# A change to a kernel

A Trainium2 kernel in Tile for eight cores. Each change is traced through the code before it is run; then its result is given, and at the end why.

## The inputs

From the reference program:

~~~python
D_MODEL = 2048
BATCH = 1
SEQ = 256
DEPTH = 1
CHUNK = 64
Q_BLOCK = 128
ATT_HEADS = 4
ATT_HEAD_DIM = 128
ATT_V_DIM = 2 * ATT_HEAD_DIM
ATT_WIDTH = ATT_HEADS * ATT_V_DIM
ROPE_THETA = 10000.0
CONV_CH = D_MODEL - ATT_WIDTH
CONV_WIDTH = 31
QK_COLS = ATT_HEADS * 2 * ATT_HEAD_DIM
IN_COLS = 2 * QK_COLS + ATT_WIDTH + 2 * CONV_CH
MIX_WIDTH = ATT_WIDTH + CONV_CH
FFN_HIDDEN = int(math.ceil(8 * D_MODEL / 3 / 256) * 256)
EPS = 1e-6
LN_EPS = 1e-5
kernel_name = "hybrid_diffattn_conformerconv_block"
_drawn_inputs = setup_float32
def setup_float32(seed: int = 0) -> dict:
    key = jax.random.key(0)
    ks = jax.random.split(key, 20)
    f32 = jnp.float32
    L = DEPTH
    d = ATT_HEAD_DIM
    nrm = lambda k, shape, s: jax.random.normal(k, shape, f32) * s
    return {
        "x": jax.random.normal(ks[0], (BATCH, SEQ, D_MODEL), f32),
        "norm1_g": 1.0 + nrm(ks[1], (L, D_MODEL), 0.02),
        "w_in": nrm(ks[2], (L, D_MODEL, IN_COLS), D_MODEL ** -0.5),
        "q_norm_g": 1.0 + nrm(ks[3], (L, d), 0.02),
        "k_norm_g": 1.0 + nrm(ks[4], (L, d), 0.02),
        "lambda_q1": nrm(ks[5], (L, d), 0.1),
        "lambda_k1": nrm(ks[6], (L, d), 0.1),
        "lambda_q2": nrm(ks[7], (L, d), 0.1),
        "lambda_k2": nrm(ks[8], (L, d), 0.1),
        "subln_g": 1.0 + nrm(ks[9], (L, ATT_V_DIM), 0.02),
        "conv_w": nrm(ks[10], (L, CONV_WIDTH, 1, CONV_CH), CONV_WIDTH ** -0.5),
        "conv_b": nrm(ks[11], (L, CONV_CH), 0.02),
        "conv_ln_g": 1.0 + nrm(ks[12], (L, CONV_CH), 0.02),
        "conv_ln_b": nrm(ks[13], (L, CONV_CH), 0.02),
        "w_out": nrm(ks[14], (L, MIX_WIDTH, D_MODEL), MIX_WIDTH ** -0.5),
        "norm2_g": 1.0 + nrm(ks[15], (L, D_MODEL), 0.02),
        "w_gate": nrm(ks[16], (L, D_MODEL, FFN_HIDDEN), D_MODEL ** -0.5),
        "w_up": nrm(ks[17], (L, D_MODEL, FFN_HIDDEN), D_MODEL ** -0.5),
        "w_down": nrm(ks[18], (L, FFN_HIDDEN, D_MODEL), FFN_HIDDEN ** -0.5),
    }
def setup_float32(seed=0):
    import zlib
    import numpy as np
    out = dict(_drawn_inputs(seed))
    spreads = {}
    factors = {'norm1_g': 2.857,
     'q_norm_g': 5.88,
     'k_norm_g': 5.66,
     'lambda_k2': 3.823,
     'subln_g': 5.333,
     'conv_b': 3.369,
     'conv_ln_g': 6.362,
     'conv_ln_b': 7.004,
     'norm2_g': 4.373}
    for name, (base, spread) in spreads.items():
        noise = np.random.default_rng([zlib.crc32(name.encode()), seed]).standard_normal(out[name].shape)
        drawn = base * np.exp(spread * noise) if base else spread * noise
        out[name] = __import__('jax').numpy.asarray(drawn.astype(out[name].dtype))
    for name, factor in factors.items():
        out[name] = (out[name] * factor).astype(out[name].dtype)
    return out
def setup_inputs():
    return {k: jnp.asarray(v).astype(jnp.bfloat16) for k, v in setup_float32(0).items()}
~~~

## The kernel

This version passes the check below.

~~~python
import numpy as np
import concourse.bass as bass
from concourse import mybir
BF = mybir.dt.bfloat16
F32 = mybir.dt.float32
ALU = mybir.AluOpType
ACTF = mybir.ActivationFunctionType
AX = mybir.AxisListType
S8 = ("core_a", "core_b", "hbm")
NT = 31
EPS = 1e-6
LN_EPS = 1e-5
def input_shard_spec():
    return {
        "conv_w": (None, None, None, S8),
        "conv_b": (None, S8),
        "conv_ln_g": (None, S8),
        "conv_ln_b": (None, S8),
        "w_out": (None, None, S8),
        "norm2_g": (None, S8),
        "w_gate": (None, None, S8),
        "w_up": (None, None, S8),
        "w_down": (None, S8, None),
    }
def _tables():
    d = 128
    inv = 10000.0 ** (-np.arange(0, d, 2, dtype=np.float32) / d)
    ang = np.arange(256, dtype=np.float32)[:, None] * inv[None, :].astype(np.float32)
    cos, sin = np.cos(ang), np.sin(ang)
    cs = np.concatenate([cos, sin], axis=1).astype(np.float32)
    eye = np.eye(128, dtype=np.float32)
    fold = np.concatenate([np.eye(64), np.eye(64)], axis=0).astype(np.float32)
    ab = np.zeros((128, 2), np.float32)
    ab[:64, 0] = 1.0
    ab[64:, 1] = -1.0
    f16 = np.zeros((128, 160), np.float32)
    f16[np.arange(128), 32 + np.arange(128) % 16] = 1.0
    blob = np.concatenate([eye, fold, ab], axis=1).astype(np.float32)
    mask = np.zeros((2, 128, 64), np.float32)
    mask[0, 0, :] = -1e30
    return cs, blob, mask.reshape(256, 64), eye, f16
def kernel(tc, ins, outs):
    nc = tc.nc
    cs_np, blob_np, mask_np, eye_np, f16_np = _tables()
    cs_d = nc.inline_tensor(cs_np, name="cs_tab")
    blob_d = nc.inline_tensor(blob_np, name="blob_tab")
    mask_d = nc.inline_tensor(mask_np, name="mask_tab")
    eye_d = nc.inline_tensor(eye_np, name="eye_tab")
    f16_d = nc.inline_tensor(f16_np, name="f16_tab")
    with (
        tc.sbuf_pool(name="sb", bufs=1) as sb,
        tc.sbuf_pool(name="wk", bufs=2) as wk,
        tc.psum_pool(name="ps", bufs=2) as ps,
    ):
        _body(tc, nc, ins, outs, sb, wk, ps, cs_d, blob_d, mask_d, eye_d, f16_d)
def _body(tc, nc, ins, outs, sb, wk, ps, cs_d, blob_d, mask_d, eye_d, f16_d):
    A = nc.scalar
    V = nc.vector
    G = nc.gpsimd
    T = nc.tensor
    x = ins["x"]
    ET = mybir.EngineType
    def pj(shape, dt=F32):
        return ps.tile(shape, dt, tag="pj", bufs=3, name="pj")
    def sm(shape, dt=F32):
        return ps.tile(shape, dt, tag="sm", bufs=3, name="sm")
    def tp(shape, dt=F32):
        return ps.tile(shape, dt, tag="tp", bufs=2, name="tp")
    def after(inst, other):
        tc.add_manual_dep(
            inst.ins,
            other.ins.name,
            mybir.DependencyInfo(mybir.DependencyClass.Sync, mybir.DependencyReason.DATA),
            reason="pace",
        )
    CH = [(h, c * 512, 512) for h in range(2) for c in range(4)][:-1] + [(1, 1536, 256), (1, 1792, 256)]
    lnR = [sb.tile([8, 256], F32, name=f"lnR{h}") for h in range(2)]
    rU = [sb.tile([128, 8, 128], BF, name=f"rU{h}") for h in range(2)]
    rA = [sb.tile([128, 8, 2, 64], BF, name=f"rA{h}") for h in range(2)]
    hgR = [sb.tile([128, 8, 2, 128], BF, name=f"hgR{h}") for h in range(2)]
    h2R = [sb.tile([8, 128], F32, name=f"h2R{h}") for h in range(2)]
    hres = sb.tile([48, 8, 256], F32, name="hres")
    eR = [sb.tile([128, n], BF, name=f"eR{i}") for i, (_, _, n) in enumerate(CH)]
    oR = [sb.tile([128, n], BF, name=f"oR{i}") for i, (_, _, n) in enumerate(CH)]
    recv = lnR + rU + rA + hgR + h2R + [hres] + eR + oR
    A.preload_act_table_set("natural_log_exp_and_others")
    pid = nc.sync.partition_id()
    par = pid % 2
    hd = pid // 2
    pidv = V.partition_id()
    parv = pidv % 2
    with tc.collective(
        replica_groups=[list(range(8))], shared_outs=[r[:] for r in recv], sems=len(recv) + 1
    ) as cc, tc.manual_schedule():
        sems = list(cc.sems)
        si = [0]
        def send(dst, src, **pat):
            s = sems[si[0]]
            si[0] += 1
            inc = cc.remote_dma_broadcast_einops(dst, src, remote_sem=s, **pat)
            cc.wait_inc(s, inc, acquire=[dst])
        def allgather(dst, src, pat):
            send(dst[:], src, repeat=pat)
        identb = sb.tile([128, 128], BF, name="identb")
        G.memset(identb[:], 0.0)
        G.affine_select(
            out=identb[:], in_=identb[:], compare_op=ALU.not_equal, fill=1.0, base=0, pattern=[[-1, 128]], channel_multiplier=1
        )
        onesb = sb.tile([128, 128], BF, name="onesb")
        onesf = sb.tile([128, 128], F32, name="onesf")
        V.memset(onesb[:], 1.0)
        V.memset(onesf[:], 1.0)
        onesm = sb.tile([8, 128], F32, name="onesm")
        V.memset(onesm[:], 1.0 / 1024)
        uT = sb.tile([128, 286], BF, name="uT")
        V.memset(uT[:, 0:30], 0.0)
        qTp = sb.tile([128, 2, 2, 128], F32, name="qTp")
        V.memset(qTp[:], 0.0)
        epsc = sb.tile([128, 2], F32, name="epsc")
        V.memset(epsc[:, 0:1], EPS)
        V.memset(epsc[:, 1:2], LN_EPS)
        e6 = epsc[:, 0:1]
        e5 = epsc[:, 1:2]
        act = sb.tile([128, 6, 256], BF, name="act")
        V.memset(act[64:128, 5, :], 0.0)
        w_in = ins["w_in"]
        xr = [sb.tile([128, 2048], BF, name=f"xr{h}", tag="x4", bufs=2) for h in range(2)]
        vt1 = sb.tile([16, 128], BF, name="vt1")
        vtA = sb.tile([34, 128], BF, name="vtA")
        vtB = sb.tile([8, 128], BF, name="vtB")
        blob = sb.tile([128, 194], F32, name="blob")
        f16 = sb.tile([128, 160], F32, name="f16")
        gqb = sb.tile([128, 128], BF, name="gqb")
        gkb = sb.tile([128, 128], BF, name="gkb")
        csk = sb.tile([128, 2, 128], F32, name="csk")
        csq = sb.tile([128, 128], F32, name="csq")
        sel = sb.tile([128, 64], F32, name="sel")
        maskf = sb.tile([128, 64], F32, name="maskf")
        xs = sb.tile([128, 2, 256], BF, name="xs")
        def wslice(k0, k1, off, n):
            return w_in[0, k0 * 128 : k1 * 128, bass.ds(off, n)].rearrange("(k p) n -> p k n", p=128)
        def w8(nm):
            return sb.tile([128, 16, 256], BF, name=nm, tag="w8", bufs=4)
        wgg = w8("wgg")
        wk_ = w8("wk_")
        wq = w8("wq")
        wv = w8("wv")
        def load_w(wt, off):
            r = []
            for kh in range(2):
                r.append(
                    nc.sync.dma_start(
                        out=wt[:, kh * 8 : kh * 8 + 8, :], in_=wslice(kh * 8, kh * 8 + 8, hd * 256 + off, 256)
                    )
                )
            return r
        sd = nc.sync.dma_start
        sd(out=vt1[:], in_=ins["norm1_g"][0, :].rearrange("(a b) -> a b", b=128))
        for hf in range(2):
            for c in range(2):
                sd(
                    out=xr[hf][:, c * 1024 : (c + 1) * 1024],
                    in_=x[0, hf * 128 : (hf + 1) * 128, c * 1024 : (c + 1) * 1024],
                )
        G.dma_start(out=vtA[0:31, :], in_=ins["conv_w"][0, :, 0, :])
        G.dma_start(out=vtA[31:32, :], in_=ins["conv_b"][:, :])
        G.dma_start(out=vtA[32:33, :], in_=ins["conv_ln_g"][:, :])
        G.dma_start(out=vtA[33:34, :], in_=ins["conv_ln_b"][:, :])
        for i, n in enumerate(("lambda_q1", "lambda_q2", "lambda_k1", "lambda_k2")):
            G.dma_start(out=vtB[4 + i : 5 + i, :], in_=ins[n][:, :])
        load_w(wk_, 1024)
        A.dma_start(out=gkb[:], in_=ins["k_norm_g"][0, :].partition_broadcast(128))
        A.dma_start(out=csk[:], in_=cs_d[:, :].rearrange("(h p) c -> p h c", p=128))
        A.dma_start(out=vtB[0:2, :], in_=ins["norm2_g"][0, :].rearrange("(a b) -> a b", b=128))
        A.dma_start(out=vtB[2:4, :], in_=ins["subln_g"][0, :].rearrange("(a b) -> a b", b=128))
        for q in range(2):
            sd(out=csq[q * 64 : q * 64 + 64, :], in_=cs_d[bass.ds(par * 64 + 128 * q, 64), :])
        sd(out=gqb[:], in_=ins["q_norm_g"][0, :].partition_broadcast(128))
        load_w(wq, 0)
        sd(out=sel[:], in_=eye_d[:, bass.ds(par * 64, 64)])
        sd(out=blob[:], in_=blob_d[:, :])
        for kh in range(2):
            for g in range(2):
                sd(
                    out=wgg[:, kh * 8 : kh * 8 + 8, g * 128 : g * 128 + 128],
                    in_=wslice(kh * 8, kh * 8 + 8, pid * 128 + (3072 + 1024 * g), 128),
                )
        sd(out=maskf[:], in_=mask_d[bass.ds(par * 128, 128), :])
        paced = load_w(wv, 2048)
        sd(out=f16[:], in_=f16_d[:, :])
        sd(out=xs[:], in_=x[0, :, bass.ds(pid * 256, 256)].rearrange("(h p) n -> p h n", p=128))
        def pace(i):
            if len(paced) >= 4:
                after(i, paced[-4])
            paced.append(i)
        wo = sb.tile([128, 16, 256], BF, name="wo")
        for q in (2, 3, 0, 1):
            pace(
                nc.sync.dma_start(
                    out=wo[:, q * 4 : q * 4 + 4, :],
                    in_=ins["w_out"][0, q * 512 : q * 512 + 512, :].rearrange("(k p) n -> p k n", p=128),
                )
            )
        xh = sb.tile([128, 16, 256], BF, name="xh", tag="x8", bufs=2)
        xl = sb.tile([128, 16, 256], BF, name="xl", tag="x8", bufs=2)
        wgu = {}
        GC = (0, 256, 448)
        def load_gu(gi):
            c0 = GC[gi]
            for g, n in enumerate(("w_gate", "w_up")):
                t = sb.tile([128, 16, 256], BF, name=f"wgu{gi}{g}", **({"tag": ("w8b", "x8")[gi - 1], "bufs": 2} if gi else {}))
                for q in range(4):
                    pace(
                        nc.sync.dma_start(
                            out=t[:, q * 4 : q * 4 + 4, :],
                            in_=ins[n][0, q * 512 : q * 512 + 512, c0 : c0 + 256].rearrange("(k p) n -> p k n", p=128),
                        )
                    )
                wgu[gi, g] = t
        wd = []
        wd2 = [None]
        def load_wd(js):
            for j in js:
                m = 64 if j == 5 else 128
                if j % 2 == 0:
                    wd2[0] = sb.tile([128, 2, 2048], BF, name=f"wd{j}", tag="w8", bufs=4)
                t = wd2[0][:, j % 2, :]
                for c in range(2):
                    pace(
                        nc.sync.dma_start(
                            out=t[0:m, c * 1024 : c * 1024 + 1024],
                            in_=ins["w_down"][0, j * 128 : j * 128 + m, c * 1024 : c * 1024 + 1024],
                        )
                    )
                wd.append(t)
        load_gu(0)
        identf = blob[:, 0:128]
        foldJ = blob[:, 128:192]
        g1p = sm([128, 16], BF)
        T.transpose(g1p[:], vt1[:], identb[0:16, 0:16])
        g1 = sb.tile([128, 16], F32, name="g1")
        V.tensor_copy(g1[:], g1p[:])
        ms1 = sb.tile([128, 2], F32, name="ms1")
        rs1 = sb.tile([128, 2], F32, name="rs1")
        epk = sb.tile([128, 2], F32, name="epk")
        def rows_of(hf):
            return slice(hf * 128, hf * 128 + 128)
        def xt_chunk(hf, c):
            rows = rows_of(hf)
            kb = slice(c * 4, c * 4 + 4)
            p = tp([128, 4, 128], BF)
            for i in range(4):
                T.transpose(p[:, i, :], xr[hf][:, (c * 4 + i) * 128 : (c * 4 + i + 1) * 128], identb[:])
            t = wk.tile([128, 4, 128], F32, name="xt", tag="xt", bufs=5)
            V.tensor_tensor(t[:], p[:], g1[:, kb].unsqueeze(2).to_broadcast([128, 4, 128]), op=ALU.mult)
            A.activation(xh[:, kb, rows], t[:], ACTF.Copy)
            return lambda e: e.tensor_tensor(xl[:, kb, rows], t[:], xh[:, kb, rows], op=ALU.subtract)
        dg = sb.tile([128, NT, 128], BF, name="dg")
        def msq(hf):
            junk = dg[:, 0:16, :].rearrange("p a b -> p (a b)")
            A.activation(junk, xr[hf][:], ACTF.Square, accum_out=ms1[:, hf : hf + 1])
            lns = wk.tile([128, 1], F32, name="lns", tag="lns")
            A.activation(lns[:], ms1[:, hf : hf + 1], ACTF.Ln, bias=e6, scale=1.0 / 2048)
            A.activation(rs1[:, hf : hf + 1], lns[:], ACTF.Exp, scale=-0.5)
        bg = []
        def fill(us):
            while bg and us > 0:
                try:
                    us -= next(bg[0])
                except StopIteration:
                    bg.pop(0)
        def drain(g):
            for _ in g:
                pass
        Ck = sb.tile([128, 2, 128], F32, name="Ck")
        Sk = sb.tile([128, 2, 128], F32, name="Sk")
        Cq = sb.tile([128, 128], F32, name="Cq")
        Sq = sb.tile([128, 128], F32, name="Sq")
        kT = sb.tile([128, 2, 256], F32, name="kT")
        vv = [sb.tile([128, 256], BF, name=f"vv{h}") for h in range(2)]
        pg = {}
        def g_gagg(hf):
            p = pj([128, 256])
            pg[hf] = p
            for kb in range(16):
                T.matmul(p[:], lhsT=xh[:, kb, rows_of(hf)], rhs=wgg[:, kb, :], start=kb == 0, stop=kb == 15)
                yield 0.134
        def normrope(p, ep, C, S):
            ss = wk.tile([128, 2], F32, name="ss", tag="ss")
            jk = wk.tile([128, 128], BF, name="jk", tag="jk")
            for c in range(2):
                A.activation(jk[:], p[:, c * 128 : c * 128 + 128], ACTF.Square, accum_out=ss[:, c : c + 1])
            rs = wk.tile([128, 2], F32, name="rsx", tag="rsx")
            A.activation(rs[:], ss[:], ACTF.Ln, bias=ep, scale=1.0 / 128)
            A.activation(rs[:], rs[:], ACTF.Exp, scale=-0.5)
            pv = p[:].rearrange("p (c d) -> p c d", c=2)
            t1 = wk.tile([128, 2, 128], F32, name="t1", tag="t1")
            t2 = wk.tile([128, 2, 128], F32, name="t2", tag="t2")
            V.tensor_tensor(t1[:], pv, C.unsqueeze(1).to_broadcast([128, 2, 128]), op=ALU.mult)
            V.tensor_tensor(t2[:, :, 0:64], pv[:, :, 64:128], S[:, 0:64].unsqueeze(1).to_broadcast([128, 2, 64]), op=ALU.mult)
            V.tensor_tensor(t2[:, :, 64:128], pv[:, :, 0:64], S[:, 64:128].unsqueeze(1).to_broadcast([128, 2, 64]), op=ALU.mult)
            V.tensor_tensor(t1[:], t1[:], t2[:], op=ALU.add)
            V.tensor_tensor(t1[:], t1[:], rs[:].unsqueeze(2).to_broadcast([128, 2, 128]), op=ALU.mult)
            return t1
        tr = {}
        def g_k(hf):
            p = pj([128, 256])
            for i in range(32):
                kb = i % 16
                xx = xh[:, kb, rows_of(hf)] if i < 16 else xl[:, kb, rows_of(hf)]
                T.matmul(p[:], lhsT=xx, rhs=wk_[:, kb, :], start=i == 0, stop=i == 31)
                yield 0.134
            tr["k", hf] = normrope(p, epk[:, hf : hf + 1], Ck[:, hf, :], Sk[:, hf, :])
        def k_T(hf):
            pt = sm([128, 2, 128])
            for c in range(2):
                T.transpose(pt[:, c, :], tr["k", hf][:, c, :], identf)
            V.tensor_copy(kT[:, :, rows_of(hf)], pt[:])
        def g_q():
            p = pj([128, 256])
            for i in range(32):
                kb = i % 16
                xx = xqh[:, kb, :] if i < 16 else xql[:, kb, :]
                T.matmul(p[:], lhsT=xx, rhs=wq[:, kb, :], start=i == 0, stop=i == 31)
                yield 0.134
            tr["q"] = normrope(p, epq[:], Cq[:], Sq[:])
        def q_T():
            pt = sm([128, 2, 128])
            for c in range(2):
                T.transpose(pt[:, c, :], tr["q"][:, c, :], identf)
            for c in range(2):
                V.tensor_copy(qTp[:, c, :, c * 64 : c * 64 + 64], pt[:, c, :].rearrange("p (h q) -> p h q", h=2))
        def g_v(hf):
            p = pj([128, 256])
            for kb in range(16):
                T.matmul(p[:], lhsT=xh[:, kb, rows_of(hf)], rhs=wv[:, kb, :], start=kb == 0, stop=kb == 15)
                yield 0.134
            A.activation(vv[hf][:], p[:], ACTF.Copy, scale=rs1[:, hf : hf + 1])
        us_ = {}
        def sig(dst, z):
            A.activation(dst, z, ACTF.Exp, scale=-1.0)
            A.activation(dst, dst, ACTF.Ln, bias=1.0)
            A.activation(dst, dst, ACTF.Exp, scale=-1.0)
        def u_z(hf):
            z = wk.tile([128, 128], F32, name="z", tag="ta")
            V.tensor_scalar(z[:], pg[hf][:, 128:256], rs1[:, hf : hf + 1], -80.0, op0=ALU.mult, op1=ALU.max)
            e = wk.tile([128, 128], F32, name="ez", tag="ge")
            us_[hf] = (z, e)
        def u_s(hf):
            z, e = us_[hf]
            sig(e[:], z[:])
        def u_m(hf):
            u = wk.tile([128, 128], BF, name="u", tag="u")
            V.scalar_tensor_tensor(
                u[:], pg[hf][:, 0:128], rs1[:, hf : hf + 1], us_[hf][1][:], op0=ALU.mult, op1=ALU.mult
            )
            us_[hf] = u
        def u_T(hf):
            pt = sm([128, 128], BF)
            T.transpose(pt[:], us_[hf][:], identb[:])
            A.activation(uT[:, 30 + hf * 128 : 158 + hf * 128], pt[:], ACTF.Copy)
        yst_ = {}
        def g_conv(hf):
            py = tp([128, 128])
            for t in range(NT):
                T.matmul(
                    py[:], lhsT=dg[:, t, :], rhs=uT[:, hf * 128 + t : hf * 128 + t + 128], start=t == 0, stop=t == NT - 1
                )
                yield 0.066
            yst = wk.tile([128, 2, 128], F32, name="yst", tag="yst")
            A.activation(yst[:, 0, :], py[:], ACTF.Identity, bias=cbc)
            A.activation(yst[:, 1, :], py[:], ACTF.Square, bias=cbc)
            yst_[hf] = yst
        def conv_stat(hf):
            pst = sm([128, 256])
            T.matmul(pst[:], lhsT=onesf[:], rhs=yst_[hf][:].rearrange("p a b -> p (a b)"), start=True, stop=True)
            st = wk.tile([1, 256], F32, name="st", tag="t2")
            V.tensor_copy(st[:], pst[0:1, :])
            allgather(lnR[hf], st[:], "R p f -> S (R p) f")
        ln_ = {}
        def ln_a(hf):
            pt = sm([128, 256])
            T.matmul(pt[:], lhsT=onesm[0:8, :], rhs=lnR[hf][:], start=True, stop=True)
            m2 = wk.tile([128, 128], F32, name="lnm2", tag="lnm2")
            A.activation(m2[:], pt[:, 0:128], ACTF.Square)
            yc = wk.tile([128, 128], F32, name="yc", tag="yc")
            V.tensor_tensor(yc[:], yst_[hf][:, 0, :], pt[:, 0:128], op=ALU.subtract)
            var = wk.tile([128, 128], F32, name="lnv", tag="lnv")
            V.tensor_tensor(var[:], pt[:, 128:256], m2[:], op=ALU.subtract)
            V.tensor_scalar(var[:], var[:], 0.0, None, op0=ALU.max)
            A.activation(var[:], var[:], ACTF.Ln, bias=e5)
            A.activation(var[:], var[:], ACTF.Exp, scale=-0.5)
            ln_[hf] = (yc, var)
        def ln_b(hf):
            yc, var = ln_[hf]
            V.scalar_tensor_tensor(yc[:], yc[:], lngc, var[:], op0=ALU.mult, op1=ALU.mult)
            V.tensor_scalar(yc[:], yc[:], lnbc, -80.0, op0=ALU.add, op1=ALU.max)
            e = wk.tile([128, 128], F32, name="lne", tag="lne")
            ln_[hf] = (yc, e)
        def ln_c(hf):
            yc, e = ln_[hf]
            sig(e[:], yc[:])
        def ln_d(hf):
            yc, e = ln_[hf]
            us = wk.tile([128, 128], BF, name="us", tag="us")
            V.tensor_tensor(us[:], yc[:], e[:], op=ALU.mult)
            allgather(rU[hf], us[:], "R p f -> S p R f")
        at_ = {}
        def att_S(hf):
            kN = hf * 128 + 128
            s = sm([128, 256])
            for c in range(2):
                T.matmul(s[:, 0:kN], lhsT=qTp[:, c, hf, :], rhs=kT[:, c, 0:kN], start=c == 0, stop=False)
            T.matmul(s[:, kN - 64 : kN], lhsT=onesb[:], rhs=maskb[:], start=False, stop=True)
            mx = wk.tile([128, 1], F32, name="mx", tag="mx")
            V.reduce_max(mx[:], s[:, 0:kN], axis=AX.X, negate=True)
            e = wk.tile([128, 256], BF, name="e", tag="e")
            l = wk.tile([128, 1], F32, name="l", tag="l")
            A.activation(e[:, 0:kN], s[:, 0:kN], ACTF.Exp, bias=mx[:], accum_out=l[:])
            V.reciprocal(l[:], l[:])
            jr = wk.tile([128, 64], BF, name="jr", tag="jr")
            V.tensor_scalar(jr[:], foldJ, l[:], coef[:], op0=ALU.mult, op1=ALU.mult)
            at_[hf] = (e, jr)
        def att_P(hf):
            e, jr = at_[hf]
            nb = hf + 1
            pw = sm([128, 2, 64])
            for b in range(nb):
                T.matmul(pw[:, b, :], lhsT=e[:, b * 128 : b * 128 + 128], rhs=jr[:], start=True, stop=True)
            wT = wk.tile([128, 2, 64], BF, name="wT", tag="wT")
            V.tensor_copy(wT[:, 0:nb, :], pw[:, 0:nb, :])
            at_[hf] = wT
        def att_V(hf):
            wT = at_[hf]
            nb = hf + 1
            pa = sm([128, 2, 64])
            for eb in range(2):
                for b in range(nb):
                    T.matmul(
                        pa[:, eb, :], lhsT=vv[b][:, eb * 128 : eb * 128 + 128], rhs=wT[:, b, :], start=b == 0, stop=b == nb - 1
                    )
            sq = wk.tile([128, 2, 64], BF, name="sqa", tag="sqa")
            A.activation(sq[:], pa[:], ACTF.Square)
            at_[hf] = (pa, sq)
        def att_N(hf):
            pa, sq = at_[hf]
            pss = sm([128, 64])
            for eb in range(2):
                T.matmul(pss[:], lhsT=onesb[:], rhs=sq[:, eb, :], start=eb == 0, stop=eb == 1)
            ra = wk.tile([128, 64], F32, name="ra", tag="ra")
            A.activation(ra[:], pss[:], ACTF.Ln, bias=e6, scale=1.0 / 256)
            A.activation(ra[:], ra[:], ACTF.Exp, scale=-0.5)
            at = wk.tile([128, 2, 64], BF, name="at", tag="at")
            for eb in range(2):
                V.scalar_tensor_tensor(
                    at[:, eb, :], pa[:, eb, :], subg[:, eb : eb + 1], ra[:], op0=ALU.mult, op1=ALU.mult
                )
            allgather(rA[hf], at[:], "R p e q -> S p R e q")
        hs = sb.tile([128, 2, 256], F32, name="hs")
        rs2 = sb.tile([128, 256], F32, name="rs2")
        sq2_ = {}
        def g_c(hf):
            hg = wk.tile([128, 2, 128], BF, name="hg", tag="hg")
            for cb in range(2):
                cols = slice(cb * 128, cb * 128 + 128)
                pc = pj([128, 128])
                T.matmul(pc[:], lhsT=xs[:, hf, cols], rhs=identb[:], start=True, stop=False)
                for h in range(4):
                    for eb in range(2):
                        T.matmul(
                            pc[:].rearrange("p (i q) -> p i q", i=2),
                            lhsT=wo[:, h * 2 + eb, cols],
                            rhs=rA[hf][:, 2 * h : 2 * h + 2, eb, :],
                            start=False,
                            stop=False,
                        )
                        yield 0.066
                for r in range(8):
                    T.matmul(pc[:], lhsT=wo[:, 8 + r, cols], rhs=rU[hf][:, r, :], start=False, stop=r == 7)
                    yield 0.066
                A.activation(hg[:, cb, :], pc[:], ACTF.Copy, scale=g2c[:, cb : cb + 1])
                V.tensor_copy(hs[:, cb, rows_of(hf)], pc[:])
            allgather(hgR[hf], hg[:], "R p c q -> S p R c q")
            sq = wk.tile([128, 2, 128], BF, name="sqh", tag="sqh")
            A.activation(sq[:], hs[:, :, rows_of(hf)], ACTF.Square)
            sq2_[hf] = sq
        def c_stat(hf):
            p2 = sm([128, 128])
            for cb in range(2):
                T.matmul(p2[:], lhsT=onesb[:], rhs=sq2_[hf][:, cb, :], start=cb == 0, stop=cb == 1)
            st = wk.tile([1, 128], F32, name="st2", tag="st2")
            V.tensor_copy(st[:], p2[0:1, :])
            allgather(h2R[hf], st[:], "R p f -> S (R p) f")
        def c_res(hf):
            ph = sm([128, 256])
            for cb in range(2):
                T.transpose(ph[:, cb * 128 : cb * 128 + 128], hs[:, cb, rows_of(hf)], identf)
            hT = wk.tile([128, 256], F32, name="hT", tag="t1")
            V.tensor_copy(hT[:], ph[:])
            send(hres[hf * 32 : hf * 32 + 16], hT[:], rearrange="R (S a) f -> S a R f")
        def rs2_stage(hf):
            p3 = sm([128, 128])
            T.matmul(p3[:], lhsT=onesf[0:8, :], rhs=h2R[hf][:], start=True, stop=True)
            lt = wk.tile([128, 128], F32, name="lt", tag="lt")
            A.activation(lt[:], p3[:], ACTF.Ln, bias=e6, scale=1.0 / 2048)
            A.activation(rs2[:, rows_of(hf)], lt[:], ACTF.Exp, scale=-0.5)
        def glu(dst, pgate, pup, rsg, rsu, m):
            ta = wk.tile([128, 128], F32, name="ta", tag="ta")
            V.tensor_tensor(ta[0:m], pgate, rsg, op=ALU.mult)
            tb = wk.tile([128, 128], F32, name="tb", tag="tb")
            V.tensor_tensor(tb[0:m], pup, rsu, op=ALU.mult)
            V.tensor_scalar(ta[0:m], ta[0:m], -80.0, None, op0=ALU.max)
            e = wk.tile([128, 128], F32, name="ge", tag="ge")
            sig(e[0:m], ta[0:m])
            V.tensor_tensor(tb[0:m], tb[0:m], ta[0:m], op=ALU.mult)
            V.tensor_tensor(dst, tb[0:m], e[0:m], op=ALU.mult)
        dp_ = {}
        def g_d(j, hf):
            p = pj([128, 2, 128])
            dp_[j, hf] = p
            for g in range(1 if j == 5 else 2):
                for kb in range(16):
                    if j == 5:
                        w = m5[:, kb, :]
                    else:
                        o = j * 128 - GC[j // 2]
                        w = wgu[j // 2, g][:, kb, o : o + 128]
                    T.matmul(p[:, g, :], lhsT=w, rhs=hgR[hf][:, kb // 2, kb % 2, :], start=kb == 0, stop=kb == 15)
                    yield 0.066
        def d_glu(j, hf):
            rw = rows_of(hf)
            p = dp_[j, hf]
            if j == 5:
                glu(act[0:64, 5, rw], p[0:64, 0, :], p[64:128, 0, :], rs2[0:64, rw], rs2[64:128, rw], 64)
            else:
                glu(act[:, j, rw], p[:, 0, :], p[:, 1, :], rs2[:, rw], rs2[:, rw], 128)
        def d_block(j, hf):
            drain(g_d(j, hf))
            d_glu(j, hf)
        def e_chunk(i):
            hf, c0, n = CH[i]
            po = pj([128, 512])
            for j in range(6):
                T.matmul(po[:, 0:n], lhsT=act[:, j, rows_of(hf)], rhs=wd[j][:, c0 : c0 + n], start=j == 0, stop=j == 5)
            ep = wk.tile([128, 512], BF, name="ep", tag="t2")
            V.tensor_copy(ep[:, 0 : n // 2], po[:, 0 : n // 2])
            A.activation(ep[:, n // 2 : n], po[:, n // 2 : n], ACTF.Copy)
            send(eR[i][:], ep[:, 0:n], rearrange="R (S a) f -> S (R a) f")
        def e_fold(i):
            hf, c0, n = CH[i]
            b = hf * 32
            pf = sm([128, 512])
            T.matmul(pf[:, 0:n], lhsT=fW[:, 32 - b : 160 - b], rhs=eR[i][:], start=True, stop=True)
            ob = wk.tile([48, 512], BF, name="ob", tag="yst")
            V.tensor_tensor(
                ob[b : b + 16, 0:n],
                pf[b : b + 16, 0:n],
                hres[b : b + 16].rearrange("a r f -> a (r f)")[:, c0 : c0 + n],
                op=ALU.add,
            )
            send(oR[i][:], ob[b : b + 16, 0:n], repeat="R a f -> S (R a) f")
            nc.sync.dma_start(out=outs[0][0, hf * 128 : hf * 128 + 128, c0 : c0 + n], in_=oR[i][:])
        def rope_tab(C, S, cs, g, e):
            e.tensor_tensor(C[:, 0:64], cs[:, 0:64], g[:, 0:64], op=ALU.mult)
            e.tensor_tensor(C[:, 64:128], cs[:, 0:64], g[:, 64:128], op=ALU.mult)
            e.tensor_tensor(S[:, 64:128], cs[:, 64:128], g[:, 0:64], op=ALU.mult)
            e.tensor_tensor(S[:, 0:64], cs[:, 64:128], g[:, 64:128], op=ALU.mult)
            e.tensor_scalar(S[:, 0:64], S[:, 0:64], -1.0, 0.0, op0=ALU.mult, op1=ALU.add)
        def diag(e, t):
            if e is A:
                A.activation(dg[:, t, :], identb[:], ACTF.Copy, scale=vc[:, t : t + 1])
            else:
                e.tensor_scalar(dg[:, t, :], identb[:], vc[:, t : t + 1], 0.0, op0=ALU.mult, op1=ALU.add)
        lo = {}
        for c in range(4):
            lo[0, c] = xt_chunk(0, c)
            lo[0, c](G)
        for c in range(4):
            lo[1, c] = xt_chunk(1, c)
        msq(0)
        msq(1)
        v2p = sm([128, 42], BF)
        T.transpose(v2p[:, 0:34], vtA[:], identb[0:34, 0:34])
        bg.append(g_k(0))
        fill(1.2)
        T.transpose(v2p[:, 34:42], vtB[:], identb[0:8, 0:8])
        for hf in range(2):
            rope_tab(Ck[:, hf, :], Sk[:, hf, :], csk[:, hf, :], gkb, G)
        gqs = sb.tile([128, 128], F32, name="gqs")
        G.tensor_scalar(gqs[:], gqb[:], 128.0**-0.5, 0.0, op0=ALU.mult, op1=ALU.add)
        rope_tab(Cq, Sq, csq, gqs, G)
        xq = sb.tile([128, 2, 16, 128], BF, name="xq", tag="w8b", bufs=2)
        xqh, xql = xq[:, 0], xq[:, 1]
        def own_rows(dst, src):
            for hf in range(2):
                V.tensor_copy(dst[:, :, hf * 64 : hf * 64 + 64], src[:, :, bass.ds(parv * 64 + 128 * hf, 64)])
        for c in range(4):
            lo[1, c](V)
        own_rows(xqh, xh)
        own_rows(xql, xl)
        vc = sb.tile([128, 42], F32, name="vc")
        V.tensor_copy(vc[:], v2p[:])
        cbc = vc[:, 31:32]
        lngc = vc[:, 32:33]
        lnbc = vc[:, 33:34]
        g2c = vc[:, 34:36]
        subg = sb.tile([128, 2], F32, name="subg")
        V.tensor_scalar(subg[:], vc[:, 36:38], 1.0 - (0.8 - 0.6), None, op0=ALU.mult)
        lamp = sb.tile([128, 2], F32, name="lamp")
        V.tensor_tensor(lamp[:], vc[:, 38:40], vc[:, 40:42], op=ALU.mult)
        V.tensor_scalar(epk[:], ms1[:], EPS / 2048, EPS * EPS, op0=ALU.mult, op1=ALU.add)
        for t in range(14, 31):
            diag(G, t)
        fill(9)
        bg.append(g_q())
        fill(2.2)
        epq = sb.tile([128, 1], F32, name="epq")
        pe = sm([128, 3])
        for hf in range(2):
            T.matmul(pe[hf * 64 : hf * 64 + 64, 0:1], lhsT=sel[:], rhs=epk[:, hf : hf + 1], start=True, stop=True)
        V.tensor_copy(epq[:], pe[:, 0:1])
        lps = sm([128, 2])
        T.matmul(lps[:], lhsT=onesf[:], rhs=lamp[:], start=True, stop=True)
        lam2 = sb.tile([128, 2], F32, name="lam2")
        A.activation(lam2[:], lps[:], ACTF.Exp)
        coef = sb.tile([128, 1], F32, name="coef")
        lam = sb.tile([128, 1], F32, name="lam")
        V.scalar_tensor_tensor(lam[:], lam2[:, 0:1], 0.8 - 0.6, lam2[:, 1:2], op0=ALU.add, op1=ALU.subtract)
        V.scalar_tensor_tensor(coef[:], lam[:], blob[:, 193:194], blob[:, 192:193], op0=ALU.mult, op1=ALU.add)
        for t in range(0, 6):
            diag(V, t)
        fill(9)
        bg.append(g_k(1))
        fill(0.6)
        k_T(0)
        fill(1.5)
        q_T()
        for t in range(6, 12):
            diag(V, t)
        for t in range(12, 14):
            diag(A, t)
        maskb = sb.tile([128, 64], BF, name="maskb")
        G.tensor_copy(maskb[:], maskf[:])
        fill(0.5)
        att_S(0)
        bg.insert(0, g_gagg(0))
        fill(1.2)
        att_P(0)
        fill(0.95)
        u_z(0)
        u_s(0)
        u_m(0)
        fill(9)
        u_T(0)
        bg.append(g_v(0))
        fill(0.4)
        load_gu(1)
        drain(g_conv(0))
        fill(0.7)
        conv_stat(0)
        fill(9)
        bg.append(g_gagg(1))
        fill(0.5)
        att_V(0)
        fill(0.4)
        att_N(0)
        fill(0.3)
        k_T(1)
        fill(0.4)
        ln_a(0)
        fill(9)
        u_z(1)
        att_S(1)
        ln_b(0)
        ln_c(0)
        u_s(1)
        ln_d(0)
        u_m(1)
        bg.append(g_v(1))
        fill(1.5)
        att_P(1)
        fill(9)
        load_gu(2)
        load_wd((0, 1, 2, 3, 4, 5))
        m5 = sb.tile([128, 16, 128], BF, name="m5", tag="x4", bufs=2)
        u_T(1)
        bg.append(g_conv(1))
        fill(0.2)
        att_V(1)
        fill(0.3)
        att_N(1)
        fill(0.1)
        drain(g_c(0))
        fill(0.6)
        c_stat(0)
        c_res(0)
        fill(9)
        bg.append(g_d(0, 0))
        fill(0.7)
        conv_stat(1)
        rs2_stage(0)
        fill(9)
        d_glu(0, 0)
        bg.append(g_d(1, 0))
        fill(1.0)
        ln_a(1)
        fill(9)
        ln_b(1)
        ln_c(1)
        ln_d(1)
        d_glu(1, 0)
        fW = sb.tile([128, 160], BF, name="fW")
        G.tensor_copy(fW[:], f16[:])
        d_block(2, 0)
        d_block(3, 0)
        drain(g_c(1))
        for g in range(2):
            G.tensor_copy(m5[:, :, g * 64 : g * 64 + 64], wgu[2, g][:, :, 192:256])
        G.memset(wd[5][64:128, :], 0.0)
        bg.append(g_d(4, 0))
        fill(1.1)
        c_stat(1)
        c_res(1)
        fill(9)
        d_glu(4, 0)
        d_block(5, 0)
        rs2_stage(1)
        for j in range(6):
            d_block(j, 1)
        n = len(CH)
        for i in range(n):
            e_chunk(i)
            if i >= 2:
                e_fold(i - 2)
        e_fold(n - 2)
        e_fold(n - 1)
~~~

## The check

Each version is built for the chip and then run in the instruction-level simulator with its race detector on. The run must end, and the outputs must be finite and agree with the reference within bounds. A version can fail by a data race, a semaphore race, a deadlock, NaN or inf, wrong values, a read of memory that it has not written, or a refusal by the build. The simulator fills memory that was never written with NaN and refuses most reads of bytes that still belong to an earlier tile. Tile gives a tile its slot at its first write; tiles of one tag take their slots in the order in which the code first writes them, while other ready work may be reordered; a deadlock over slots is found when the kernel is built.

## Change 1, to the kernel above

~~~diff
--- before.py
+++ after.py
@@ -190,8 +190,9 @@
         sd(out=f16[:], in_=f16_d[:, :])
         sd(out=xs[:], in_=x[0, :, bass.ds(pid * 256, 256)].rearrange("(h p) n -> p h n", p=128))
         def pace(i):
-            if len(paced) >= 4:
-                after(i, paced[-4])
+            w = 4 if len(paced) < 12 else 3
+            if len(paced) >= w:
+                after(i, paced[-w])
             paced.append(i)
         wo = sb.tile([128, 16, 256], BF, name="wo")
         for q in (2, 3, 0, 1):
@@ -310,6 +311,11 @@
                 xx = xh[:, kb, rows_of(hf)] if i < 16 else xl[:, kb, rows_of(hf)]
                 T.matmul(p[:], lhsT=xx, rhs=wk_[:, kb, :], start=i == 0, stop=i == 31)
                 yield 0.134
+            if hf == 0:
+                k_rope(hf, p)
+            else:
+                tr["kp"] = p
+        def k_rope(hf, p):
             tr["k", hf] = normrope(p, epk[:, hf : hf + 1], Ck[:, hf, :], Sk[:, hf, :])
         def k_T(hf):
             pt = sm([128, 2, 128])
@@ -412,6 +418,10 @@
             for c in range(2):
                 T.matmul(s[:, 0:kN], lhsT=qTp[:, c, hf, :], rhs=kT[:, c, 0:kN], start=c == 0, stop=False)
             T.matmul(s[:, kN - 64 : kN], lhsT=onesb[:], rhs=maskb[:], start=False, stop=True)
+            at_[hf] = s
+        def att_E(hf):
+            kN = hf * 128 + 128
+            s = at_[hf]
             mx = wk.tile([128, 1], F32, name="mx", tag="mx")
             V.reduce_max(mx[:], s[:, 0:kN], axis=AX.X, negate=True)
             e = wk.tile([128, 256], BF, name="e", tag="e")
@@ -609,7 +619,7 @@
         lamp = sb.tile([128, 2], F32, name="lamp")
         V.tensor_tensor(lamp[:], vc[:, 38:40], vc[:, 40:42], op=ALU.mult)
         V.tensor_scalar(epk[:], ms1[:], EPS / 2048, EPS * EPS, op0=ALU.mult, op1=ALU.add)
-        for t in range(14, 31):
+        for t in range(11, 31):
             diag(G, t)
         fill(9)
         bg.append(g_q())
@@ -627,102 +637,102 @@
         lam = sb.tile([128, 1], F32, name="lam")
         V.scalar_tensor_tensor(lam[:], lam2[:, 0:1], 0.8 - 0.6, lam2[:, 1:2], op0=ALU.add, op1=ALU.subtract)
         V.scalar_tensor_tensor(coef[:], lam[:], blob[:, 193:194], blob[:, 192:193], op0=ALU.mult, op1=ALU.add)
+        for t in range(6, 11):
+            diag(A, t)
         for t in range(0, 6):
             diag(V, t)
+        maskb = sb.tile([128, 64], BF, name="maskb")
         fill(9)
+        drain(g_gagg(0))
+        G.tensor_copy(maskb[:], maskf[:])
         bg.append(g_k(1))
         fill(0.6)
         k_T(0)
-        fill(1.5)
-        q_T()
-        for t in range(6, 12):
-            diag(V, t)
-        for t in range(12, 14):
-            diag(A, t)
-        maskb = sb.tile([128, 64], BF, name="maskb")
-        G.tensor_copy(maskb[:], maskf[:])
-        fill(0.5)
-        att_S(0)
-        bg.insert(0, g_gagg(0))
-        fill(1.2)
-        att_P(0)
-        fill(0.95)
+        fill(0.3)
         u_z(0)
         u_s(0)
+        q_T()
         u_m(0)
-        fill(9)
+        fill(0.4)
+        att_S(0)
         u_T(0)
-        bg.append(g_v(0))
+        att_E(0)
         fill(0.4)
         load_gu(1)
-        drain(g_conv(0))
-        fill(0.7)
+        bg.insert(0, g_conv(0))
+        fill(1.5)
+        att_P(0)
+        fill(0.55)
+        bg.insert(0, g_v(0))
+        fill(0.8)
         conv_stat(0)
-        fill(9)
-        bg.append(g_gagg(1))
-        fill(0.5)
+        fill(1.3)
+        bg.insert(0, g_gagg(1))
+        fill(0.3)
         att_V(0)
-        fill(0.4)
+        fill(0.2)
+        ln_a(0)
+        fill(0.2)
         att_N(0)
-        fill(0.3)
-        k_T(1)
-        fill(0.4)
-        ln_a(0)
-        fill(9)
-        u_z(1)
-        att_S(1)
         ln_b(0)
         ln_c(0)
+        fill(1.42)
+        ln_d(0)
+        u_z(1)
         u_s(1)
-        ln_d(0)
         u_m(1)
+        fill(9)
+        k_rope(1, tr["kp"])
+        u_T(1)
+        drain(g_c(0))
+        bg.append(g_conv(1))
+        fill(0.8)
+        c_stat(0)
+        c_res(0)
+        fill(9)
         bg.append(g_v(1))
-        fill(1.5)
-        att_P(1)
+        fill(0.5)
+        k_T(1)
+        fill(0.3)
+        conv_stat(1)
+        att_S(1)
+        att_E(1)
         fill(9)
         load_gu(2)
         load_wd((0, 1, 2, 3, 4, 5))
         m5 = sb.tile([128, 16, 128], BF, name="m5", tag="x4", bufs=2)
-        u_T(1)
-        bg.append(g_conv(1))
-        fill(0.2)
+        bg.append(g_d(0, 0))
+        fill(0.3)
+        att_P(1)
+        fill(0.3)
         att_V(1)
-        fill(0.3)
+        rs2_stage(0)
+        fill(0.4)
         att_N(1)
-        fill(0.1)
-        drain(g_c(0))
-        fill(0.6)
-        c_stat(0)
-        c_res(0)
-        fill(9)
-        bg.append(g_d(0, 0))
-        fill(0.7)
-        conv_stat(1)
-        rs2_stage(0)
         fill(9)
         d_glu(0, 0)
         bg.append(g_d(1, 0))
-        fill(1.0)
+        fill(0.3)
         ln_a(1)
-        fill(9)
         ln_b(1)
         ln_c(1)
+        fill(9)
         ln_d(1)
         d_glu(1, 0)
         fW = sb.tile([128, 160], BF, name="fW")
         G.tensor_copy(fW[:], f16[:])
         d_block(2, 0)
-        d_block(3, 0)
         drain(g_c(1))
         for g in range(2):
             G.tensor_copy(m5[:, :, g * 64 : g * 64 + 64], wgu[2, g][:, :, 192:256])
         G.memset(wd[5][64:128, :], 0.0)
-        bg.append(g_d(4, 0))
+        bg.append(g_d(3, 0))
         fill(1.1)
         c_stat(1)
         c_res(1)
         fill(9)
-        d_glu(4, 0)
+        d_glu(3, 0)
+        d_block(4, 0)
         d_block(5, 0)
         rs2_stage(1)
         for j in range(6):
~~~

### Trace

1. The diff in order.
 - `pace`: the distance drops from 4 to 3 once `paced` holds 12 entries. DMA waits only.
 - `g_k`/`k_rope`: the rope of half 1 is deferred; `tr["kp"]` keeps a `pj` PSUM tile alive.
 - `att_S` is split into `att_S` and `att_E`; `at_[hf]` first holds an `sm` PSUM tile.
 - `diag` split: G takes t 11–30, A takes 6–10, V takes 0–5. All write `dg`.
 - Main order: `g_gagg(0)` is drained early; `g_conv(0)`, `g_v(0)` and `g_gagg(1)` go to the front of `bg` with small `fill` budgets; `k_rope(1)`, `g_c(0)`, `g_conv(1)` and `g_v(1)` move; blocks 3 and 4 of `g_d` exchange the filled place.

2. `pace`. `paced` begins as the two DMAs of `load_w(wv, 2048)`. Entries 0 to 11 use distance 4, later ones use 3. Could entry 12 wait on something issued after it? `after(i, paced[-w])` runs before `paced.append(i)`, so entry 12 waits on entry 9. The target is always an earlier DMA on the same queue, so no cycle comes from here.

3. `dg` coverage. V writes `range(0, 6)`, A writes `range(6, 11)`, G writes `range(11, 31)`: 6 + 5 + 20 = 31 = `NT`, with no gap or overlap. All three read `vc` after `V.tensor_copy(vc[:], v2p[:])`. The operands are SBUF for G. All are issued before `g_conv(0)` is inserted.

4. `pj` slots (3). First writes in order: `g_k(0)`, `g_q`, `g_gagg(0)`, `g_k(1)`, `g_v(0)`, `g_gagg(1)`, then `g_c(0)`. `g_k(1)` takes the slot of `g_k(0)`, whose `k_rope(0, p)` ran inside `fill(9)`. `g_gagg(1)` takes the slot freed by `u_m(0)`, issued earlier. While `tr["kp"]` is held, the other two slots serve `g_v(0)` and `g_gagg(1)`. `k_rope(1, tr["kp"])` stands before `drain(g_c(0))`, and its preceding `fill(9)` exceeds the 32 × 0.134 = 4.29 that `g_k(1)` can need, so `kp` is set and the readers of its tile are traced before `g_c(0)`.

5. `sm` slots (3). After `att_S(0)`, `s` lives to `att_E(0)` with only `u_T(0)`'s tile between. Does `att_P` meet a tile instead of a tuple? `att_E(0)` precedes `att_P(0)`, and the unchanged tail sets `at_[hf] = (e, jr)`; the same order holds for half 1. `maskb` is written by `G.tensor_copy(maskb[:], maskf[:])` before `att_S(0)`.

6. `g_conv(0)`: it has 31 yields of 0.066, then a tail that writes `yst_[0]`. `fill(1.5)`: after 22 steps 0.048 remains, so a 23rd runs. `fill(0.55)`: 8 steps bring the total to 31 and leave 0.022, which is above zero, so the next call runs the tail and ends the generator; the remainder buys one step of `g_k(1)`. `conv_stat(0)` therefore finds `yst_[0]` written. This margin holds by 0.022.

7. `g_v(0)`: the same count. It is inserted fresh at index 0, with 16 yields of 0.134 and then the tail `A.activation(vv[hf][:], p[:], ACTF.Copy, ...)`, which only a 17th `next` runs.
 - `fill(0.8)`: after 5 steps 0.130 remains; the 6th makes −0.004. Stop. Total 6.
 - `conv_stat(0)` does not touch `bg`.
 - `fill(1.3)`: after 9 steps 0.094 remains; the 10th makes −0.040. Stop. Total 16.
 The generator now stands suspended on its 16th yield: the last matmul is issued, the tail is not.

8. Does anything resume it before the reader? The next line is `bg.insert(0, g_gagg(1))`, so `bg[0]` is now `g_gagg(1)`. `fill(0.3)` takes 3 steps of `g_gagg(1)` (0.032 is left after two) and none of `g_v(0)`. Then `att_V(0)` issues `lhsT=vv[b][:, eb * 128 : eb * 128 + 128]` with `nb = 1`, so `b = 0`: it reads `vv[0]`.

9. Who else writes `vv[0]`? It is made by `vv = [sb.tile([128, 256], BF, name=f"vv{h}") for h in range(2)]`, and its sole writer is the `g_v` tail. That tail comes later: `g_gagg(1)` has 3 steps, then 2 in `fill(0.2)`, 2 in the second `fill(0.2)`, totalling 7. In `fill(1.42)` 9 more finish its matmuls (1.206 spent), the next call ends it, and the following one resumes `g_v(0)` and finally writes `vv[0]`. By then `att_V(0)`, `att_N(0)` and `ln_b(0)` are already issued. In the kernel before, `fill(9)` stood between `bg.append(g_v(0))` and `att_V(0)` and ran the tail; that removed line carried the order.

10. Can tracked dependencies put the write ahead? They follow traced order: a read traced before the write makes the write wait for the read. So the matmul takes bytes of `vv[0]` that nothing has written, or a tile that has had no first write and hence no slot. The error does not depend on engine timing.

11. Remaining places. `u_z(1)` follows the end of `g_gagg(1)` in step 9. `k_T(1)` follows `k_rope(1)`. `conv_stat(1)` follows a `fill(9)` that ends `g_conv(1)`. `att_V(1)` follows the `fill(9)` that ends `g_v(1)`, after which `load_gu(2)` and `load_wd` reuse `x8` and `w8` tiles whose readers are already issued. `g_d(3, 0)` has 32 × 0.066 = 2.11 of work, covered by `fill(1.1)` and `fill(9)` before `d_glu(3, 0)`. `m5` is filled before `d_block(5, 0)`. No second fault appears here.

12. Weighing. The read of `vv[0]` in `att_V(0)` ahead of its only writer is certain on every schedule. NaN would spread only if the read were carried through; a build stopping over the unplaced tile is a less likely form. The forecast is that the version fails by a read of memory never written.

Verdict before the run: it reads memory that it has not written, or goes out of bounds (chance of passing: 4 in 100).

### Result

The version read memory that it had not written, or went out of bounds.

~~~text
concourse.bass_interp.WorkerFailure: Worker process crashed during simulation: 1 (exit code 1), 2 (exit code 1), 3 (exit code 1), 4 (exit code 1), 5 (exit code 1), 6 (exit code 1), 7 (exit code 1), 8 (exit code 1)
Worker 1 raised RuntimeError: Attempt to read data for sbuf tensor vv0_245 (id: 76) accessed memory that's uninitialized
(The other workers' errors are in this exception's `raised`, and on stderr.)
~~~

## Trying a fix

Steps 7 to 9 found this fault. The message's `vv0_245` is `vv[0]`, read by `att_V(0)` while `g_v(0)` stands at yield 16. The tail needs `fill(1.3)` to exceed 10 × 0.134 = 1.34; a budget of 1.4 runs it with 0.06 to spare.

~~~diff
--- before.py
+++ after.py
@@ -667,5 +667,5 @@
         fill(0.8)
         conv_stat(0)
-        fill(1.3)
+        fill(1.4)
         bg.insert(0, g_gagg(1))
         fill(0.3)
~~~

Ten steps leave 0.06, so the next call runs the tail of `g_v(0)` and writes `vv[0]` before `att_V(0)`; the remainder buys one step of `g_k(1)`. Its `pj` tile is released earlier than before. `g_gagg(1)` still makes 3 + 2 + 2 + 9 = 16 steps before `u_z(1)`, and `g_k(1)` still ends in `fill(9)`. The remaining risk is a second fault in the later reordering that the crash hid. Chance of passing: 88 in 100.

The patched version passed the check.

The run confirms that `vv[0]` gets its write before `att_V(0)` and that no further fault shows in the check; it says nothing of a chip, where the patched version was not run. The patch cures the fault and gives up no part of the change; it only brings the tail and a step of `g_k(1)` forward. It still rests on a budget, with 0.06 to spare. `fill(0.55)`, with 0.022, is a place to make firmer.

## Why change 1 failed

Rule, from the code: `fill` stops when its budget is spent, so a generator's tail is sure to be traced only once the generator has been run to exhaustion, and a generator inserted at index 0 keeps the one behind it from moving until it has itself ended. The simulator's check for uninitialized reads does the rest.

In the kernel before, the `fill(9)` ahead of `att_V(0)` ran the tail. A chip (not run) would be harmed too: the program itself multiplies stale SBUF bytes.

The trace in hindsight. The forecast was right, and by the real cause. Steps 7 to 9 decided it, and they hold, as does the count of `g_conv(0)` in step 6.

The result settles the doubt of steps 10 and 12: the build did place the tile, and the simulator refused the read as uninitialized, so neither a build refusal nor a NaN carried through occurred. Step 11 named no second fault, and the pass of the patched version bears that out.

To carry over. When generator work is paced by time budgets and a reorder replaces a generous `fill` with tight ones, count the `next` calls to the one past the last yield, and check that this tail runs before the first reader even after another generator is inserted in front.
